# A change to a kernel

A Trainium2 kernel in Tile for eight cores. Each change is traced through the code before it is run; then its result is given, and at the end why.

## The inputs

From the reference program:

~~~python
D_MODEL = 1024
BATCH = 1
SEQ = 1024
DEPTH = 1
D_HEAD = 64
A_WIDTH = D_MODEL // 4
B_HEADS = (D_MODEL // 2) // D_HEAD
B_WIDTH = B_HEADS * D_HEAD
C_WIDTH = D_MODEL // 4
D_MIX = A_WIDTH + B_WIDTH + C_WIDTH
SPLIT_SIZES = (A_WIDTH, A_WIDTH, A_WIDTH,
               B_WIDTH, B_WIDTH, B_WIDTH,
               C_WIDTH, C_WIDTH)
IN_COLS = sum(SPLIT_SIZES)
DILATED_BRANCHES = ((128, 1), (512, 4), (2048, 16))
BLK = 128
NUM_BUCKETS = 32
MAX_DISTANCE = 2048
SHORT_CONV = 3
CONFORMER_CONV = 31
FFN_CONV = 3
D_FF = ((8 * D_MODEL // 3 + 127) // 128) * 128
EPS = 1e-6
NEG = -1e30
kernel_name = 'hybrid_shortconv_dilatedattn_conformer_trunk'
_drawn_inputs = setup_float32
def setup_float32(seed: int = 0) -> dict:
    key = jax.random.key(0)
    ks = jax.random.split(key, 20)
    f32 = jnp.float32
    def nrm(k, shape, scale):
        return jax.random.normal(k, shape, f32) * scale
    return {
        'x': nrm(ks[0], (BATCH, SEQ, D_MODEL), 1.0),
        'norm_mix_g': 1.0 + nrm(ks[1], (DEPTH, D_MODEL), 0.02),
        'w_in': nrm(ks[2], (DEPTH, D_MODEL, IN_COLS), D_MODEL ** -0.5),
        'conv_a_w': nrm(ks[3], (DEPTH, SHORT_CONV, A_WIDTH), SHORT_CONV ** -0.5),
        'conv_c_w': nrm(ks[4], (DEPTH, CONFORMER_CONV, C_WIDTH), CONFORMER_CONV ** -0.5),
        'conv_c_b': nrm(ks[5], (DEPTH, C_WIDTH), 0.02),
        'ln_c_g': 1.0 + nrm(ks[6], (DEPTH, C_WIDTH), 0.02),
        'ln_c_b': nrm(ks[7], (DEPTH, C_WIDTH), 0.02),
        'out_norm_g': 1.0 + nrm(ks[8], (DEPTH, D_MIX), 0.02),
        'w_out': nrm(ks[9], (DEPTH, D_MIX, D_MODEL), D_MIX ** -0.5),
        'norm_ffn_g': 1.0 + nrm(ks[10], (DEPTH, D_MODEL), 0.02),
        'w_up': nrm(ks[11], (DEPTH, D_MODEL, 2 * D_FF), D_MODEL ** -0.5),
        'conv_f_w': nrm(ks[12], (DEPTH, FFN_CONV, 2 * D_FF), FFN_CONV ** -0.5),
        'w_down': nrm(ks[13], (DEPTH, D_FF, D_MODEL), D_FF ** -0.5),
        'rel_bias': nrm(ks[14], (NUM_BUCKETS, B_HEADS), 0.5),
        'final_g': 1.0 + nrm(ks[15], (D_MODEL,), 0.02),
    }
def setup_float32(seed=0):
    import zlib
    import numpy as np
    out = dict(_drawn_inputs(seed))
    spreads = {}
    factors = {'conv_c_b': 3.675,
     'ln_c_g': 5.919,
     'ln_c_b': 7.292,
     'out_norm_g': 3.947,
     'norm_ffn_g': 5.157,
     'final_g': 2.867}
    for name, (base, spread) in spreads.items():
        noise = np.random.default_rng([zlib.crc32(name.encode()), seed]).standard_normal(out[name].shape)
        drawn = base * np.exp(spread * noise) if base else spread * noise
        out[name] = __import__('jax').numpy.asarray(drawn.astype(out[name].dtype))
    for name, factor in factors.items():
        out[name] = (out[name] * factor).astype(out[name].dtype)
    return out
def setup_inputs():
    return {k: jnp.asarray(v).astype(jnp.bfloat16) for k, v in setup_float32(0).items()}
~~~

## The kernel

This version passes the check below. Parts that the changes do not touch are left out, as marked.

~~~python
import math
import ml_dtypes
import numpy as np
import concourse.bass as bass
import concourse.tile as tile
from concourse import mybir
BF = mybir.dt.bfloat16
F32 = mybir.dt.float32
AF = mybir.ActivationFunctionType
ALU = mybir.AluOpType
AX = mybir.AxisListType
NEG = -1e30
EPS = 1e-6
S = 1024
D = 1024
DFF = 2816
L1, L3 = 383, 255
def input_shard_spec():
    return {}
def _bucket(dist):
    d = np.maximum(dist, 1).astype(np.float32)
    large = 16 + (np.log(d / np.float32(16)) / np.float32(math.log(128.0)) * np.float32(16)).astype(np.int32)
    large = np.minimum(large, 31)
    return np.where(dist < 16, dist, large)
def _onehots():
    cols = []
    for dil in (1, 4):
        m = np.arange(L1)
        for rel in (255 - m, m - 127):
            cols.append((rel, (rel >= 0) & (rel <= 128), dil))
    m = np.arange(L1)
    m3 = np.arange(L3)
    for rel in (127 - m3, m3 - 127):
        cols.append((rel, (rel >= 0) & (rel % 2 == 0), 8))
    out = []
    for rel, ok, dil in cols:
        b = _bucket(np.maximum(rel, 0) * dil)
        a = np.zeros((33, rel.size), np.float32)
# ... lines 39 to 43 left out
        out.append(a)
    return out
def _consts():
    ident = np.eye(128, dtype=np.float32)
    p = np.arange(128)
    A2 = np.zeros((128, 4, 128), np.float32)
    for r in range(4):
        A2[p, r, 4 * (p % 32) + r] = 1
    A3 = np.zeros((128, 8, 128), np.float32)
    for i in range(8):
        A3[p, i, 8 * (p % 16) + i] = 1
    m2 = (p[:, None] // 32 == np.arange(4)[None]).astype(np.float32)
    m3 = (p[:, None] // 16 == np.arange(8)[None]).astype(np.float32)
    return np.concatenate(
        [ident, -ident, ident[::-1], A2.reshape(128, -1), A3.reshape(128, -1), m2, m3], axis=1
    ).astype(ml_dtypes.bfloat16)
def kernel(tc, ins, outs):
    nc = tc.nc
    out = outs[0]
    x = ins["x"][0]
    w_in = ins["w_in"][0].rearrange("(k p) n -> p k n", p=128)
    w_out = ins["w_out"][0]
# ... lines 66 to 71 stand in the diff
    hm = np.ones((8, 128), np.float32)
    hm[0] = 0
    hm_t = nc.inline_tensor(hm, name="c_hm")
    scr = nc.dram_tensor("c_scr", [1, ohw], BF)
    I32 = mybir.dt.int32
    pid = nc.sync.partition_id()
    from contextlib import ExitStack
    with ExitStack() as st:
        pool = st.enter_context(tc.sbuf_pool(name="main", bufs=1))
        psum = st.enter_context(tc.psum_pool(name="ps", bufs=6))
        psacc = st.enter_context(tc.psum_pool(name="psacc", bufs=1))
        early_cm = ExitStack()
        early = early_cm.enter_context(tc.sbuf_pool(name="early", bufs=1))
        def PS(shape, dt=F32, name="ps"):
            return psum.tile(shape, dt, name=name, tag="ps")
        rb = pool.tile([33, 1], BF, name="rb")
        nc.vector.memset(rb[32:33, :], 1.0)
        nc.sync.dma_start(out=rb[0:32, :], in_=ins["rel_bias"][:, bass.ds(pid, 1)])
        xts = []
        xT = early.tile([128, 8, 32 + S], BF, name="xT")
        vec = early.tile([70, 128], BF, name="vec")
        vecb = early.tile([24, 128], BF, name="vecb")
        cfl = pool.tile([44, 3, 128], BF, name="cf")
        gb8 = early.tile([8, 64], BF, name="gb8")
        VO = {}
        rows = [0, 0]
        def vrow(eng, which, nm, src, n):
            t = (vec, vecb)[which]
            r = rows[which]
            eng.dma_start(out=t[r : r + n, :], in_=src)
            VO[nm] = (which, r)
            rows[which] += n
        wqkv = early.tile([128, 8, 192], BF, name="wqkv")
        oht = early.tile([33, ohw], BF, name="oht")
        idn = pool.tile([128, 384], BF, name="idn")
        cst = early.tile([128, 1548], BF, name="cst")
        nc.scalar.dma_start(out=oht[:], in_=oh_t[:, :])
        nc.scalar.dma_start(out=idn[:], in_=cst_t[:, 0:384])
        ident = idn[:, 0:128]
# ... lines 111 to 118 left out
        def load_x(i):
            xt = early.tile([128, D], BF, name="xt", tag="xt", bufs=8)
            nc.sync.dma_start(out=xt[:], in_=x[128 * i : 128 * i + 128, :])
            xts.append(xt)
        for i in range(4):
            load_x(i)
        for j in range(3):
            nc.sync.dma_start(
                out=wqkv[:, :, 64 * j : 64 * j + 64],
                in_=w_in[:, :, bass.ds(pid * 64 + 768 + 512 * j, 64)],
            )
        for i in range(4, 8):
            load_x(i)
# ... lines 132 to 138 stand in the diff
        nc.vector.memset(ones[:, 1, :], 1.0 / 512)
        nc.vector.memset(ones[:, 2, :], 1.0 / 1024)
        one1 = pool.tile([128, 1], F32, name="one1")
        nc.vector.memset(one1[:], 1.0)
        nc.gpsimd.memset(xT[:, :, 0:32], 0.0)
        nc.gpsimd.memset(Rr[:, 0:32], 0.0)
        oT = [psacc.tile([128, 512], F32, name=f"oT{i}") for i in range(2)]
# ... lines 146 to 181 stand in the diff
        for kk in range(2):
            nc.sync.dma_start(out=w_a[:, 4 * kk : 4 * kk + 4, :], in_=w_in[:, 4 * kk : 4 * kk + 4, 0:768])
        vrow(nc.sync, 1, "lg", ins["ln_c_g"][0].rearrange("(h p) -> h p", p=128), 2)
        vrow(nc.sync, 1, "lb", ins["ln_c_b"][0].rearrange("(h p) -> h p", p=128), 2)
        nc.sync.dma_start(out=gb8[:], in_=ins["out_norm_g"][0, 256:768].rearrange("(h p) -> h p", p=64))
        dg = early.tile([128, 62, 128], BF, name="dg")
        P1 = early.tile([128, 8, 256], BF, name="P1")
        P2a = early.tile([128, 4, 256], BF, name="P2a")
        P2b = early.tile([128, 4, 128], BF, name="P2b")
        P3 = early.tile([128, 8, 128], BF, name="P3")
        qa = early.tile([65, S], BF, name="qa")
        ka = early.tile([65, S], BF, name="ka")
        vT = early.tile([64, S], BF, name="vT")
        dr = early.tile([65, 1024], F32, name="dr")
        num = early.tile([64, 1024], BF, name="num")
        woa = early.tile([128, 2, D], BF, name="woa")
        wob = early.tile([64, 8, D], BF, name="wob")
        woc = early.tile([128, 2, D], BF, name="woc")
        nc.sync.dma_start(out=wob[:], in_=w_out[256:768, :].rearrange("(k p) n -> p k n", p=64))
        vrow(nc.sync, 1, "goa", ins["out_norm_g"][0, 0:256].rearrange("(h p) -> h p", p=128), 2)
        vrow(nc.sync, 1, "goc", ins["out_norm_g"][0, 768:1024].rearrange("(h p) -> h p", p=128), 2)
# ... lines 203 to 208 left out
        def load_wup(t, c):
# ... lines 210 to 212 left out
            wup.append(t)
# ... lines 214 to 216 left out
        def vtrans(which):
            n = rows[which]
            vps = PS([128, n], BF, name="vps")
            nc.tensor.transpose(vps[:], (vec, vecb)[which][0:n, :], ident[0:n, 0:n])
            nc.vector.tensor_copy(vecT[which][:, 0:n], vps[:])
# ... lines 222 to 228 stand in the diff
        junk = early.tile([128, D], BF, name="junk")
        nc.gpsimd.memset(ka[64:65, :], 1.0)
        def xtile(i):
            tp = PS([128, 8, 128], BF, name="tp")
            for k in range(8):
# ... lines 234 to 244 stand in the diff
                    nc.tensor.matmul(
                        rp[:, j, :],
                        lhsT=rsb[:, w, 4 * n + j : 4 * n + j + 1].to_broadcast([128, 128]),
                        rhs=ident,
                        start=(w == 0),
# ... lines 250 to 287 stand in the diff
            nc.vector.tensor_tensor(hTo[:], hTo[:], ro[:].unsqueeze(1).to_broadcast([128, 8, 160]), op=ALU.mult)
            nc.vector.tensor_copy(xTo[:], xT[:, :, bass.ds(pdve + 30, 130)])
        Vb = []
        for b in range(3):
            vb = early.tile([128, 8, 128], BF, name=f"V{b}")
            nc.gpsimd.memset(vb[:, :, 64:128], 1.0)
            Vb.append(vb)
        def vtrans3(b):
            vp = PS([128, 8, 64], BF, name="vp")
            for i in range(8):
                if b == 0:
                    src = vT[:, 128 * i : 128 * i + 128]
                elif b == 1:
                    r, n = i // 2, i % 2
                    src = vT[:, 512 * n + r : 512 * n + 512 : 4]
                else:
                    src = vT[:, i : 1024 : 8]
                nc.tensor.transpose(vp[:, i, :], src, ident[0:64, 0:64])
            nc.scalar.copy(Vb[b][:, :, 0:64], vp[:])
        u = pool.tile([128, 2, 160], BF, name="u")
        def cproj(h):
            cp = PS([128, 2, 160], name="cp")
            for j in (1, 0):
                for k in range(8):
                    c = 256 * j + 128 * h
# ... lines 313 to 319 stand in the diff
            for j in range(3):
                c = 256 * j + 128 * h
                for k in range(8):
                    nc.tensor.matmul(ap[:, j, :], lhsT=w_a[:, k, c : c + 128], rhs=hTo[:, k, 28:160], start=(k == 0), stop=(k == 7))
            nc.scalar.copy(asb[:, h, :, :], ap[:])
        q64, k64 = qa[0:64, :], ka[0:64, :]
# ... lines 326 to 332 left out
        def score(dst, q, k, bias):
            nc.tensor.matmul(dst, lhsT=q, rhs=k, start=True, stop=False)
            nc.tensor.matmul(dst, lhsT=flip, rhs=bias, start=False, stop=True)
        def rmax(dst, src):
            nc.vector.tensor_reduce(dst, src, axis=AX.X, op=ALU.max)
        def qb(n):
            return q64[:, 128 * n : 128 * n + 128]
        def g1(n):
            sp = PS([128, 2, 256], name="sp")
            for j in range(2):
                score(sp[:, j, :], qb(n + j), k64[:, 128 * (n + j - 1) : 128 * (n + j + 1)], T1)
            rmax(m1[:, n : n + 2], sp[:])
        def g1e():
            sp = PS([128, 512], name="sp")
            score(sp[:, 0:256], qb(7), k64[:, 768:1024], T1)
            score(sp[:, 256:384], qb(0), k64[:, 0:128], T1[:, 128:256])
            rmax(m1[:, 7:8], sp[:, 0:256])
            rmax(m1[:, 0:1], sp[:, 256:384])
        def g2(rr):
            sp = PS([128, 2, 256], name="sp")
            for j in range(2):
                r = 2 * rr + j
                score(sp[:, j, :], q4[:, r, 128:256], k4[:, r, :], T2)
            rmax(m2[:, 1, 2 * rr : 2 * rr + 2], sp[:])
        def g2e():
            sp = PS([128, 4, 128], name="sp")
            for r in range(4):
                score(sp[:, r, :], q4[:, r, 0:128], k4[:, r, 0:128], T2[:, 128:256])
            rmax(m2[:, 0, :], sp[:])
        def g3(h):
            sp = PS([128, 4, 128], name="sp")
            for j in range(4):
# ... lines 365 to 373 stand in the diff
            X2[:],
            m2[:].rearrange("p n r -> p r n").unsqueeze(3).to_broadcast([128, 4, 2, 4]),
# ... lines 376 to 384 stand in the diff
            m3[:].unsqueeze(2).to_broadcast([128, 8, 8]),
# ... lines 386 to 423 stand in the diff
        nc.vector.tensor_copy(gbT[:], gbps[:])
        for h in range(8):
# ... lines 426 to 432 stand in the diff
            nc.gpsimd.tensor_scalar(ta[:], ah[:, 0:130], V("ca", h), None, op0=ALU.mult)
            for j in (1, 2):
                tb = pool.tile([128, 130], F32, name="tb", tag="tb", bufs=2)
# ... lines 436 to 523 stand in the diff
                n = 4 * bk + j
                nc.tensor.matmul(rps[:, j, :], lhsT=rdb[:, n : n + 1].to_broadcast([128, 64]), rhs=ident, start=True, stop=True)
            nc.vector.tensor_tensor(
                ysend[:, 4 * bk : 4 * bk + 4, 2:130],
                rps[:],
                num[:, 512 * bk : 512 * bk + 512].rearrange("p (s t) -> p s t", s=4),
# ... lines 530 to 537 stand in the diff
            inc = cc.remote_dma_broadcast_einops(yrecv[:], ysend[:], remote_sem=recv, rearrange="R p S f -> S p R f")
            cc.wait_inc(recv, inc, acquire=[yrecv[:]])
        ones256, ones512, ones1024 = ones[:, 0, :], ones[:, 1, :], ones[:, 2, :]
# ... lines 541 to 587 stand in the diff
            t = late.tile([128, 2, D], BF, name=f"wdn{c}")
            nc.sync.dma_start(out=t[:], in_=w_down[:, 2 * c : 2 * c + 2, :])
# ... lines 590 to 595 stand in the diff
            op = PS([128, nm, 130], name="op")
            for j in range(nm):
                ms = slice(128 * (m0 + j), 128 * (m0 + j) + 128)
                for h in range(2):
                    nc.tensor.matmul(op[:, j, :], lhsT=woa[:, h, ms], rhs=ya[:, h, :], start=(h == 0), stop=False)
                for h in range(2):
                    nc.tensor.matmul(op[:, j, :], lhsT=woc[:, h, ms], rhs=yc[:, h, :], start=False, stop=(h == 1))
            nc.vector.tensor_tensor(x2p[:, m0 : m0 + nm, :], op[:], xTo[:, m0 : m0 + nm, :], op=ALU.add)
        cfps = PS([128, 3, 64], BF, name="cfps")
        for j in range(3):
# ... lines 606 to 618 stand in the diff
            for j in range(nm):
                ms = slice(128 * (m0 + j), 128 * (m0 + j) + 128)
                for h in range(8):
                    nc.tensor.matmul(op[:, j, :], lhsT=wob[:, h, ms], rhs=yrecv[:, h, :], start=(h == 0), stop=(h == 7))
            ob3 = pool.tile([128, nm, 130], F32, name="ob3", tag="ob3", bufs=2)
            nc.vector.tensor_tensor(ob3[:], op[:], rbn[:].unsqueeze(1).to_broadcast([128, nm, 130]), op=ALU.mult)
            ms = slice(m0, m0 + nm)
            nc.vector.tensor_tensor(x2T[:, ms, :], ob3[:], x2p[:, ms, :], op=ALU.add)
# ... lines 627 to 639 stand in the diff
        for h in range(2):
            for k in range(4):
                nc.tensor.matmul(
                    dn[h][:, 128 * k : 128 * k + 128],
                    lhsT=x2T[:, 4 * h + k, 2:130],
                    rhs=ident,
                    start=(k == 0),
                    stop=False,
                    skip_group_check=True,
                )
        def down(m):
            for h in range(2):
                nc.tensor.matmul(
# ... lines 653 to 657 left out
                    skip_group_check=True,
                )
        for m in range(22):
            up = PS([128, 2, 130], name="up")
            cv = []
            for j in range(2):
                for k in range(8):
                    nc.tensor.matmul(up[:, j, :], lhsT=wup[m // 2][:, k, j, 128 * (m % 2) : 128 * (m % 2) + 128], rhs=h2T[:, k, :], start=(k == 0), stop=(k == 7))
                ci = 22 * j + m
                t = wk.tile([128, 128], F32, name=f"t{j}", tag=f"t{j}")
                nc.scalar.activation(t[:], up[:, j, 2:130], AF.Copy, scale=cfT[:, 2, ci : ci + 1])
                for q in (1, 0):
                    nc.vector.scalar_tensor_tensor(
                        t[:], up[:, j, q : q + 128], cfT[:, q, ci : ci + 1], t[:], op0=ALU.mult, op1=ALU.add
                    )
                cv.append(t)
            sg = wk.tile([128, 128], F32, name="sg", tag="sg")
            nc.scalar.activation(sg[:], cv[0][:], AF.Silu)
            nc.gpsimd.tensor_tensor(gT[:, m, :], sg[:], cv[1][:], op=ALU.mult)
            if m >= 6:
                down(m - 6)
        for m in range(16, 22):
            down(m)
        fs = pool.tile([128, 4], F32, name="fs")
        jk = late.tile([128, 512], BF, name="jk")
# ... lines 683 to 689 stand in the diff
                ob[:, 512 * h : 512 * h + 512], dn[h][:], fs[:, 3:4], gfin[:, 512 * h : 512 * h + 512], op0=ALU.mult, op1=ALU.mult
            )
        oall = pool.tile([128, 8, D], BF, name="oall", tag="gather")
        with tc.collective(replica_groups=groups, shared_outs=[oall[:]], sems=1) as cc:
# ... lines 694 to 697 left out
~~~

## The check

Each version is built for the chip and then run in the instruction-level simulator with its race detector on. The run must end, and the outputs must be finite and agree with the reference within bounds. A version can fail by a data race, a semaphore race, a deadlock, NaN or inf, wrong values, a read of memory that it has not written, or a refusal by the build. The simulator fills memory that was never written with NaN and refuses most reads of bytes that still belong to an earlier tile. Tile gives a tile its slot at its first write; tiles of one tag take their slots in the order in which the code first writes them, while other ready work may be reordered; a deadlock over slots is found when the kernel is built. The race detector takes semaphore waits and drains, with what follows from them, as order. Queue order serves between TensorE's matmuls and transposes, except in the row-tile case below; on another engine it does not order a compute instruction's write after an earlier compute instruction's read, whatever the distance. It also counts as data races, when nothing orders them, two engines on one PSUM bank and 32-partition quadrant, reads included; two matmuls from different row tiles of one tiling mode into one bank and quadrant; and two Pool instructions in which different Q7 cores both read or both write the same 16 partitions, the cores being counted from each operand's start partition. A wait on an engine's compute instruction covers its earlier compute instructions. Most reads of SBUF or PSUM bytes last written under another tensor's name are refused, padding included.

## Change 1, to the kernel above

~~~diff
--- before.py
+++ after.py
@@ -66,6 +66,7 @@
     w_up = ins["w_up"][0].rearrange("(k p) n -> p k n", p=128)
     w_down = ins["w_down"][0].rearrange("(k p) n -> p k n", p=128)
     oh = _onehots()
+    oh.append(np.zeros((33, -sum(a.shape[1] for a in oh) % 128), np.float32))
     ohw = sum(a.shape[1] for a in oh)
     oh_t = nc.inline_tensor(np.concatenate(oh, axis=1).astype(ml_dtypes.bfloat16), name="c_oh")
     cst_t = nc.inline_tensor(_consts(), name="c_cst")
@@ -132,7 +133,6 @@
         hmask = pool.tile([128, 1], F32, name="hmask")
         nc.sync.dma_start(out=hmask[:], in_=hm_t[bass.ds(pid, 1), :].rearrange("a p -> p a"))
         Rr = early.tile([128, 32 + S], F32, name="Rr")
-        bvec = early.tile([1, ohw], BF, name="bvec")
         ones = pool.tile([128, 4, 128], BF, name="ones")
         nc.vector.memset(ones[:, 3, :], 1.0)
         nc.vector.memset(ones[:, 0, :], 1.0 / 256)
@@ -146,36 +146,37 @@
         def warm(n):
             for _ in range(n):
                 nc.tensor.matmul(oT[0][:], lhsT=ones[:, 3, :], rhs=ones[:].rearrange("p a b -> p (a b)"), start=True, stop=True, skip_group_check=True)
-        warm(6)
-        def rsq(eng, dst, src, shape, nm, scale=1.0):
-            a = pool.tile(shape, F32, name=nm + "a", tag="rsqa")
-            t = pool.tile(shape, F32, name=nm + "t", tag="rsqt")
-            y = pool.tile(shape, F32, name=nm + "y", tag="rsqy")
-            eng.tensor_scalar(a[:], src, scale, EPS, op0=ALU.mult, op1=ALU.add)
-            eng.tensor_scalar(t[:].bitcast(I32), a[:].bitcast(I32), 1, None, op0=ALU.logical_shift_right)
-            eng.tensor_scalar(y[:].bitcast(I32), t[:].bitcast(I32), -1, 0x5F3759DF, op0=ALU.mult, op1=ALU.add)
-            for it in range(2):
-                eng.tensor_tensor(t[:], y[:], y[:], op=ALU.mult)
-                eng.scalar_tensor_tensor(t[:], t[:], -0.5, a[:], op0=ALU.mult, op1=ALU.mult)
-                eng.scalar_tensor_tensor(dst if it == 1 else y[:], t[:], 1.5, y[:], op0=ALU.add, op1=ALU.mult)
+        cmat = pool.tile([128, 2, 128], BF, name="cmat")
+        nc.gpsimd.memset(cmat[:, 1, :], -1.0 / 256)
+        mhalf = pool.tile([128, 4], F32, name="mhalf")
+        nc.gpsimd.memset(mhalf[:], -0.5)
+        MS = mybir.EngineType
+        ms1 = ExitStack()
+        ms1.enter_context(tc.manual_schedule(engines={MS.PE, MS.Activation, MS.DVE}))
+        warm(4)
         offs = np.cumsum([0] + [a.shape[1] for a in oh])
-        for o in range(0, ohw, 512):
-            n = min(512, ohw - o)
-            bp = PS([1, n], name="bp")
-            nc.tensor.matmul(bp[:], lhsT=rb[:], rhs=oht[:, o : o + n], start=True, stop=True)
-            nc.vector.tensor_copy(bvec[:, o : o + n], bp[:])
-        nc.gpsimd.dma_start(out=scr[:, :], in_=bvec[:])
+        nb = ohw // 128
+        bp = PS([128, nb], name="bp")
+        for b in range(nb):
+            nc.tensor.matmul(bp[:, b : b + 1], lhsT=oht[:, 128 * b : 128 * b + 128], rhs=rb[:], start=True, stop=True)
+        bvt = early.tile([128, nb], BF, name="bvt")
+        nc.vector.tensor_copy(bvt[:], bp[:])
+        bq = PS([nb, 128], BF, name="bq")
+        nc.tensor.transpose(bq[:], bvt[:], ident)
+        bvec = early.tile([nb, 128], BF, name="bvec")
+        nc.vector.tensor_copy(bvec[:], bq[:])
+        nc.gpsimd.dma_start(out=scr[:, :].rearrange("o (b p) -> (o b) p", p=128), in_=bvec[:])
         T12 = early.tile([128, 4, 256], BF, name="T12")
         T33 = early.tile([128, 2, 128], BF, name="T33")
-        nc.gpsimd.dma_start(out=T12[:], in_=bass.AP(scr, 0, [[1, 128], [L1, 4], [1, 256]]))
-        nc.gpsimd.dma_start(out=T33[:], in_=bass.AP(scr, int(offs[4]), [[1, 128], [L3, 2], [1, 128]]))
         T1, TT1, T2, TT2 = (T12[:, i, :] for i in range(4))
         T3, TT3 = (T33[:, i, :] for i in range(2))
         w_c = early.tile([128, 8, 512], BF, name="w_c")
         w_a = early.tile([128, 8, 768], BF, name="w_a")
-        nc.gpsimd.memset(w_c[0:1, 0, 0:1], 0.0)
         for kk in range(2):
             nc.sync.dma_start(out=w_c[:, 4 * kk : 4 * kk + 4, :], in_=w_in[:, 4 * kk : 4 * kk + 4, 2304:2816])
+            if kk == 0:
+                nc.sync.dma_start(out=T12[:], in_=bass.AP(scr, 0, [[1, 128], [L1, 4], [1, 256]]))
+                nc.sync.dma_start(out=T33[:], in_=bass.AP(scr, int(offs[4]), [[1, 128], [L3, 2], [1, 128]]))
         nc.sync.dma_start(out=cst[:], in_=cst_t[:, 384:1932])
         vrow(nc.sync, 1, "ca", ins["conv_a_w"][0].rearrange("j (h p) -> (j h) p", p=128), 6)
         vrow(nc.sync, 1, "cb", ins["conv_c_b"][0].rearrange("(h p) -> h p", p=128), 2)
@@ -222,7 +223,6 @@
         def V(nm, i=0):
             w, r = VO[nm]
             return vecT[w][:, r + i : r + i + 1]
-        vtrans(0)
         ss = pool.tile([128, 8], F32, name="ss")
         rs = pool.tile([128, 8], F32, name="rs")
         rsb = pool.tile([128, 2, 8], BF, name="rsb")
@@ -234,11 +234,13 @@
                 nc.tensor.transpose(tp[:, k, :], xts[i][:, 128 * k : 128 * k + 128], ident)
             nc.scalar.activation(junk[:], xts[i][:], AF.Square, accum_out=ss[:, i : i + 1])
             nc.vector.tensor_copy(xT[:, :, 32 + 128 * i : 160 + 128 * i], tp[:])
+        def rstd(n):
+            g = slice(4 * n, 4 * n + 4)
+            nc.gpsimd.tensor_scalar(rs[:, g], ss[:, g], 1.0 / D, EPS, op0=ALU.mult, op1=ALU.add)
+            nc.gpsimd.tensor_tensor(rs[:, g], rs[:, g], mhalf[:], op=ALU.pow)
+            nc.gpsimd.tensor_copy(rsb[:, 0, g], rs[:, g])
+            nc.gpsimd.tensor_tensor(rsb[:, 1, g], rs[:, g], rsb[:, 0, g], op=ALU.subtract)
         def rows_of_rstd(n):
-            g = slice(4 * n, 4 * n + 4)
-            rsq(nc.vector, rs[:, g], ss[:, g], [128, 4], f"rx{n}", 1.0 / D)
-            nc.vector.tensor_copy(rsb[:, 0, g], rs[:, g])
-            nc.vector.tensor_tensor(rsb[:, 1, g], rs[:, g], rsb[:, 0, g], op=ALU.subtract)
             rp = PS([128, 4, 128], name="rrp")
             for j in range(4):
                 for w in range(2):
@@ -250,38 +252,60 @@
                         stop=(w == 1),
                     )
             nc.scalar.copy(Rr[:, 32 + 512 * n : 544 + 512 * n], rp[:].rearrange("p j q -> p (j q)"))
-        def qkv(n):
+        zps, zvs = {}, {}
+        def zqk(n):
+            xs = slice(32 + 512 * n, 544 + 512 * n)
+            zps[n] = PS([128, 512], name="zqk")
+            for k in range(8):
+                nc.tensor.matmul(zps[n][:], lhsT=wqkv[:, k, 0:128], rhs=xT[:, k, xs], start=(k == 0), stop=(k == 7))
+        def zv(n):
+            xs = slice(32 + 512 * n, 544 + 512 * n)
+            zvs[n] = PS([64, 512], name="zv")
+            for k in range(8):
+                nc.tensor.matmul(zvs[n][:], lhsT=wqkv[:, k, 128:192], rhs=xT[:, k, xs], start=(k == 0), stop=(k == 7))
+        def evac(n):
             sl = slice(512 * n, 512 * n + 512)
             xs = slice(32 + 512 * n, 544 + 512 * n)
-            zp = PS([128, 512], name="zqk")
-            for k in range(8):
-                nc.tensor.matmul(zp[:], lhsT=wqkv[:, k, 0:128], rhs=xT[:, k, xs], start=(k == 0), stop=(k == 7))
-            zv = PS([64, 512], name="zv")
-            for k in range(8):
-                nc.tensor.matmul(zv[:], lhsT=wqkv[:, k, 128:192], rhs=xT[:, k, xs], start=(k == 0), stop=(k == 7))
-                if k == 3:
-                    rows_of_rstd(n)
-            nc.vector.scalar_tensor_tensor(qa[0:64, sl], zp[0:64, :], 0.125, Rr[0:64, xs], op0=ALU.mult, op1=ALU.mult)
-            nc.vector.tensor_tensor(ka[0:64, sl], zp[64:128, :], Rr[64:128, xs], op=ALU.mult)
-            nc.vector.tensor_tensor(vT[:, sl], zv[:], Rr[0:64, xs], op=ALU.mult)
-        for i in range(4):
-            xtile(i)
+            nc.vector.scalar_tensor_tensor(qa[0:64, sl], zps[n][0:64, :], 0.125, Rr[0:64, xs], op0=ALU.mult, op1=ALU.mult)
+            nc.vector.tensor_tensor(ka[0:64, sl], zps[n][64:128, :], Rr[64:128, xs], op=ALU.mult)
+            nc.vector.tensor_tensor(vT[:, sl], zvs[n][:], Rr[0:64, xs], op=ALU.mult)
+        xtile(0)
+        vtrans(0)
+        nc.vector.tensor_scalar(cmat[:, 0, :], ident, -1.0 / 256, None, op0=ALU.add)
         for k in range(8):
             nc.vector.tensor_scalar(wqkv[:, k, :], wqkv[:, k, :], V("g_mix", k), None, op0=ALU.mult)
-        for h in range(2):
-            for j in range(31):
+        for i in range(1, 4):
+            xtile(i)
+        dga = 0
+        def dgs(n):
+            nonlocal dga
+            for i in range(dga, dga + n):
+                h, j = i // 31, i % 31
                 nc.gpsimd.tensor_scalar(dg[:, 2 * j + h, :], ident, V("cc", 2 * j + h), 0.5, op0=ALU.mult, op1=ALU.mult)
+            dga += n
+        dgs(8)
+        rstd(0)
+        dgs(8)
+        zqk(0)
         xtile(4)
-        qkv(0)
-        for i in range(5, 8):
-            xtile(i)
-        qkv(1)
+        xtile(5)
+        zv(0)
+        rows_of_rstd(0)
+        xtile(6)
+        xtile(7)
+        rstd(1)
+        dgs(46)
+        evac(0)
+        zqk(1)
+        rows_of_rstd(1)
+        zv(1)
         pact = nc.scalar.partition_id() * 128
         pdve = nc.vector.partition_id() * 128
         hTo = early.tile([128, 8, 160], BF, name="hTo")
         xTo = pool.tile([128, 8, 130], BF, name="xTo")
         for k in range(8):
             nc.scalar.activation(hTo[:, k, :], xT[:, k, bass.ds(pact, 160)], AF.Copy, scale=V("g_mix", k))
+        evac(1)
         def own():
             ro = pool.tile([128, 160], BF, name="ro")
             nc.vector.tensor_copy(ro[:], Rr[:, bass.ds(pdve, 160)])
@@ -313,7 +337,7 @@
                     nc.tensor.matmul(cp[:, j, :], lhsT=w_c[:, k, c : c + 128], rhs=hTo[:, k, :], start=(k == 0), stop=(k == 7))
             th = pool.tile([128, 160], F32, name=f"sig{h}")
             nc.scalar.activation(th[:], cp[:, 1, :], AF.Tanh, scale=0.5)
-            nc.vector.scalar_tensor_tensor(u[:, h, :], th[:], 1.0, cp[:, 0, :], op0=ALU.add, op1=ALU.mult)
+            return lambda: nc.vector.scalar_tensor_tensor(u[:, h, :], th[:], 1.0, cp[:, 0, :], op0=ALU.add, op1=ALU.mult)
         asb = pool.tile([128, 2, 3, 132], BF, name="asb")
         def aproj(h):
             ap = PS([128, 3, 132], name="ap")
@@ -365,9 +389,18 @@
                 i = 4 * h + j
                 score(sp[:, j, :], q8[:, i, :], k8[:, i, :], T3)
             rmax(m3[:, 4 * h : 4 * h + 4], sp[:])
+        uc = pool.tile([128, 2, 130], BF, name="uc")
+        cps = []
+        def conv(h, lo, hi):
+            if lo == 0:
+                cps.append(PS([128, 130], name="cvp"))
+            for j in range(lo, hi):
+                nc.tensor.matmul(cps[h][:], lhsT=dg[:, 2 * j + h, :], rhs=u[:, h, j : j + 130], start=(j == 0), stop=(j == 30))
+            if hi == 31:
+                nc.scalar.activation(uc[:, h, :], cps[h][:], AF.Identity, bias=V("cb", h))
         g2(0)
+        g2(1)
         own()
-        g2(1)
         g2e()
         X2 = pool.tile([128, 4, 2, 4], BF, name="X2")
         nc.vector.tensor_tensor(
@@ -376,9 +409,9 @@
             mk2.unsqueeze(1).unsqueeze(1).to_broadcast([128, 4, 2, 4]),
             op=ALU.mult,
         )
-        cproj(0)
         g3(0)
         g3(1)
+        u0 = cproj(0)
         X3 = pool.tile([128, 8, 8], BF, name="X3")
         nc.vector.tensor_tensor(
             X3[:],
@@ -386,38 +419,39 @@
             mk3.unsqueeze(1).to_broadcast([128, 8, 8]),
             op=ALU.mult,
         )
-        cproj(1)
         g1(1)
+        u1 = cproj(1)
         g1(3)
+        u0()
+        g1(5)
         aproj(0)
-        g1(5)
         g1e()
+        vtrans(1)
         mp = PS([128, 16], name="mp")
         for r in range(4):
             nc.tensor.matmul(mp[:, 0:8], lhsT=A2[:, r, :], rhs=X2[:, r, :, :], start=(r == 0), stop=(r == 3))
         for i in range(8):
             nc.tensor.matmul(mp[:, 8:16], lhsT=A3[:, i, :], rhs=X3[:, i, :], start=(i == 0), stop=(i == 7))
-        aproj(1)
         mj = pool.tile([128, 8], BF, name="mj")
         nc.vector.tensor_tensor(mj[:], mp[:, 0:8], m1[:], op=ALU.max)
         nc.vector.tensor_tensor(mj[:], mp[:, 8:16], mj[:], op=ALU.max)
+        conv(0, 0, 8)
+        rp = [PS([128, 512], name="rp") for _ in range(2)]
         for n in range(2):
-            rp = PS([128, 512], name="rp")
             for j in range(4):
                 nc.tensor.matmul(
-                    rp[64:65, 128 * j : 128 * j + 128],
+                    rp[n][64:65, 128 * j : 128 * j + 128],
                     lhsT=mj[:, 4 * n + j : 4 * n + j + 1],
                     rhs=negid,
                     start=True,
                     stop=True,
                 )
-            if n == 0:
-                nc.vector.tensor_copy(qa[64:65, 0:512], rp[64:65, :])
-            else:
-                nc.scalar.copy(qa[64:65, 512:1024], rp[64:65, :])
+        nc.vector.tensor_copy(qa[64:65, 0:512], rp[0][64:65, :])
+        nc.scalar.copy(qa[64:65, 512:1024], rp[1][64:65, :])
+        u1()
+        conv(0, 8, 31)
         for b in range(3):
             vtrans3(b)
-        vtrans(1)
         gbps = PS([64, 8], BF, name="gbps")
         nc.tensor.transpose(gbps[:], gb8[:], ident[0:8, 0:8])
         gbT = pool.tile([64, 8], F32, name="gbT")
@@ -426,7 +460,7 @@
             nc.vector.tensor_scalar(wob[:, h, :], wob[:, h, :], gbT[:, h : h + 1], None, op0=ALU.mult)
         ya = pool.tile([128, 2, 130], BF, name="ya")
         yaf = pool.tile([128, 2, 130], F32, name="yaf")
-        for h in range(2):
+        def apath(h):
             ah = pool.tile([128, 132], F32, name=f"ah{h}")
             nc.gpsimd.tensor_tensor(ah[:], asb[:, h, 2, :], asb[:, h, 0, :], op=ALU.mult)
             ta = pool.tile([128, 130], F32, name=f"ta{h}")
@@ -436,88 +470,87 @@
                 nc.gpsimd.tensor_scalar(tb[:], ah[:, j : j + 130], V("ca", 2 * j + h), None, op0=ALU.mult)
                 nc.gpsimd.tensor_tensor(ta[:], ta[:], tb[:], op=ALU.add)
             nc.gpsimd.tensor_tensor(yaf[:, h, :], asb[:, h, 1, 2:132], ta[:], op=ALU.mult)
+        apath(0)
         qf4 = qa[:].rearrange("p (s r) -> p r s", r=4)
         kf4 = ka[:].rearrange("p (s r) -> p r s", r=4)
         qf8 = qa[:].rearrange("p (s r) -> p r s", r=8)
         kf8 = ka[:].rearrange("p (s r) -> p r s", r=8)
-        for kk in range(4):
+        first = [True, True]
+        def pv(bank, dst, v, p, last=False):
+            nc.tensor.matmul(dst, lhsT=v, rhs=p, start=first[bank], stop=last, skip_group_check=True)
+            first[bank] = False
+        o4 = [t[:].rearrange("p (s r) -> p r s", r=4) for t in oT]
+        o8 = [t[:].rearrange("p (s r) -> p r s", r=8) for t in oT]
+        def s1(kk):
             sp = PS([128, 2, 256], name="sp")
             for j in range(2):
                 kb = 2 * kk + j
                 w = 256 if kb < 7 else 128
-                score(
-                    sp[:, j, 0:w],
-                    ka[:, 128 * kb : 128 * kb + 128],
-                    qa[:, 128 * kb : 128 * kb + w],
-                    TT1[:, 0:w],
-                )
+                score(sp[:, j, 0:w], ka[:, 128 * kb : 128 * kb + 128], qa[:, 128 * kb : 128 * kb + w], TT1[:, 0:w])
             if kk < 3:
                 nc.scalar.activation(P1[:, 2 * kk : 2 * kk + 2, :], sp[:], AF.Exp)
             else:
                 nc.scalar.activation(P1[:, 6, :], sp[:, 0, :], AF.Exp)
                 nc.scalar.activation(P1[:, 7, 0:128], sp[:, 1, 0:128], AF.Exp)
-        for rr in range(2):
+        def v1(kk):
+            for kb in (2 * kk, 2 * kk + 1):
+                for j in range(2 if kb < 7 else 1):
+                    q = kb + j
+                    pv(q // 4, oT[q // 4][:, 128 * (q % 4) : 128 * (q % 4) + 128], Vb[0][:, kb, :], P1[:, kb, 128 * j : 128 * j + 128])
+        def s2(rr):
             sp = PS([128, 2, 256], name="sp")
             for j in range(2):
                 r = 2 * rr + j
                 score(sp[:, j, :], kf4[:, r, 0:128], qf4[:, r, :], TT2)
             nc.scalar.activation(P2a[:, 2 * rr : 2 * rr + 2, :], sp[:], AF.Exp)
-        sp = PS([128, 4, 128], name="sp")
-        for r in range(4):
-            score(sp[:, r, :], kf4[:, r, 128:256], qf4[:, r, 128:256], TT2[:, 0:128])
-        nc.scalar.activation(P2b[:], sp[:], AF.Exp)
-        for h in range(2):
+        def v2(rr):
+            for r in (2 * rr, 2 * rr + 1):
+                pv(0, o4[0][:, r, :], Vb[1][:, 2 * r, :], P2a[:, r, 0:128])
+                pv(1, o4[1][:, r, :], Vb[1][:, 2 * r, :], P2a[:, r, 128:256])
+        def s2b():
+            sp = PS([128, 4, 128], name="sp")
+            for r in range(4):
+                score(sp[:, r, :], kf4[:, r, 128:256], qf4[:, r, 128:256], TT2[:, 0:128])
+            nc.scalar.activation(P2b[:], sp[:], AF.Exp)
+        def v2b():
+            for r in range(4):
+                pv(1, o4[1][:, r, :], Vb[1][:, 2 * r + 1, :], P2b[:, r, :])
+        def s3(h):
             sp = PS([128, 4, 128], name="sp")
             for j in range(4):
                 i = 4 * h + j
                 score(sp[:, j, :], kf8[:, i, :], qf8[:, i, :], TT3)
             nc.scalar.activation(P3[:, 4 * h : 4 * h + 4, :], sp[:], AF.Exp)
-        first = [True, True]
-        def pv(bank, dst, v, p, last=False):
-            nc.tensor.matmul(dst, lhsT=v, rhs=p, start=first[bank], stop=last, skip_group_check=True)
-            first[bank] = False
-        for kb in range(8):
-            for j in range(2 if kb < 7 else 1):
-                q = kb + j
-                pv(q // 4, oT[q // 4][:, 128 * (q % 4) : 128 * (q % 4) + 128], Vb[0][:, kb, :], P1[:, kb, 128 * j : 128 * j + 128])
-        o4 = [t[:].rearrange("p (s r) -> p r s", r=4) for t in oT]
-        for r in range(4):
-            pv(0, o4[0][:, r, :], Vb[1][:, 2 * r, :], P2a[:, r, 0:128])
-            pv(1, o4[1][:, r, :], Vb[1][:, 2 * r, :], P2a[:, r, 128:256])
-            pv(1, o4[1][:, r, :], Vb[1][:, 2 * r + 1, :], P2b[:, r, :])
-        o8 = [t[:].rearrange("p (s r) -> p r s", r=8) for t in oT]
-        for bk in range(2):
-            for i in range(8):
-                pv(bk, o8[bk][:, i, :], Vb[2][:, i, :], P3[:, i, 64 * bk : 64 * bk + 64], last=(i == 7))
-        uc = pool.tile([128, 2, 130], BF, name="uc")
-        cps = []
-        def conv(h, lo, hi):
-            if lo == 0:
-                cps.append(PS([128, 130], name="cvp"))
-            for j in range(lo, hi):
-                nc.tensor.matmul(cps[h][:], lhsT=dg[:, 2 * j + h, :], rhs=u[:, h, j : j + 130], start=(j == 0), stop=(j == 30))
-            if hi == 31:
-                nc.scalar.activation(uc[:, h, :], cps[h][:], AF.Identity, bias=V("cb", h))
+        def v3(h):
+            for bk in range(2):
+                for i in range(4 * h, 4 * h + 4):
+                    pv(bk, o8[bk][:, i, :], Vb[2][:, i, :], P3[:, i, 64 * bk : 64 * bk + 64], last=(i == 7))
+        ev = [(s1, v1, 0), (s1, v1, 1), (s1, v1, 2), (s1, v1, 3), (s2, v2, 0), (s2, v2, 1), (lambda _: s2b(), lambda _: v2b(), 0), (s3, v3, 0), (s3, v3, 1)]
+        for i, (a, _, k) in enumerate(ev):
+            a(k)
+            if i >= 2:
+                ev[i - 2][1](ev[i - 2][2])
+        aproj(1)
+        apath(1)
+        for _, b, k in ev[-2:]:
+            b(k)
         ysend = pool.tile([64, 8, 130], BF, name="ysend")
         yrecv = pool.tile([64, 8, 130], BF, name="yrecv")
         nc.vector.memset(ysend[:, 0, 0:2], 0.0)
         rdb = pool.tile([128, 8], BF, name="rdb")
         dps = PS([128, 8], name="dps")
-        conv(0, 0, 6)
+        nc.vector.tensor_copy(dr[64:65, 0:512], oT[0][64:65, :])
+        nc.scalar.copy(dr[64:65, 512:1024], oT[1][64:65, :])
+        nc.scalar.copy(num[:, 0:512], oT[0][0:64, :])
+        nc.vector.tensor_copy(num[:, 512:1024], oT[1][0:64, :])
+        conv(1, 0, 8)
         for bk in range(2):
-            sl = slice(512 * bk, 512 * bk + 512)
-            if bk == 0:
-                nc.vector.tensor_copy(dr[64:65, sl], oT[bk][64:65, :])
-                nc.vector.tensor_copy(num[:, sl], oT[bk][0:64, :])
-            else:
-                nc.scalar.copy(dr[64:65, sl], oT[bk][64:65, :])
-                nc.scalar.copy(num[:, sl], oT[bk][0:64, :])
             for j in range(4):
                 n = 4 * bk + j
                 nc.tensor.matmul(dps[:, n : n + 1], lhsT=dr[64:65, 128 * n : 128 * n + 128], rhs=one1[64:65, :], start=True, stop=True)
-            with nc.allow_low_precision("the product is rounded to bf16"):
-                nc.vector.reciprocal(rdb[:, 4 * bk : 4 * bk + 4], dps[:, 4 * bk : 4 * bk + 4])
-            conv(0, 6 + 6 * bk, 12 + 6 * bk)
+        with nc.allow_low_precision("the product is rounded to bf16"):
+            nc.vector.reciprocal(rdb[:], dps[:])
+        conv(1, 8, 14)
         for bk in range(2):
             rps = PS([64, 4, 128], name="rps")
             for j in range(4):
@@ -530,8 +563,8 @@
                 op=ALU.mult,
             )
         nc.vector.tensor_copy(ysend[:, 1:8, 0:2], ysend[:, 0:7, 128:130])
-        conv(0, 18, 31)
-        conv(1, 0, 31)
+        conv(1, 14, 31)
+        ms1.close()
         groups = [list(range(8))]
         with tc.collective(replica_groups=groups, shared_outs=[yrecv[:]], sems=1) as cc:
             (recv,) = cc.sems
@@ -541,47 +574,31 @@
         def colsum(dst, lhsT, rhs3, n):
             for h in range(n):
                 nc.tensor.matmul(dst, lhsT=lhsT, rhs=rhs3[:, h, :], start=(h == 0), stop=(h == n - 1))
-        sq3 = pool.tile([128, 2, 130], BF, name="sq3")
-        nc.scalar.activation(sq3[:], yaf[:], AF.Square)
-        vp4 = PS([128, 130], name="vp4")
-        colsum(vp4[:], ones256, sq3, 2)
-        ra = pool.tile([128, 130], F32, name="ra")
-        rsq(nc.vector, ra[:], vp4[:], [128, 130], "ra")
-        for h in range(2):
-            nc.vector.scalar_tensor_tensor(ya[:, h, :], yaf[:, h, :], V("goa", h), ra[:], op0=ALU.mult, op1=ALU.mult)
-        mup = PS([128, 130], name="mup")
-        colsum(mup[:], ones256, uc, 2)
-        du = pool.tile([128, 2, 130], F32, name="du")
-        for h in range(2):
-            nc.vector.scalar_tensor_tensor(du[:, h, :], mup[:], -1.0, uc[:, h, :], op0=ALU.mult, op1=ALU.add)
-        sq2 = pool.tile([128, 2, 130], BF, name="sq2")
-        nc.scalar.activation(sq2[:], du[:], AF.Square)
-        vp2 = PS([128, 130], name="vp2")
-        colsum(vp2[:], ones256, sq2, 2)
-        rc = pool.tile([128, 130], F32, name="rc")
-        rsq(nc.vector, rc[:], vp2[:], [128, 130], "rc")
-        yc = pool.tile([128, 2, 130], BF, name="yc")
-        ec = pool.tile([128, 2, 130], F32, name="ec")
-        for h in range(2):
-            nc.vector.tensor_tensor(du[:, h, :], du[:, h, :], rc[:], op=ALU.mult)
-            nc.vector.tensor_scalar(du[:, h, :], du[:, h, :], V("lg", h), V("lb", h), op0=ALU.mult, op1=ALU.add)
-        nc.scalar.activation(ec[:], du[:], AF.Tanh, scale=0.5)
-        nc.vector.tensor_scalar(ec[:], ec[:], 0.5, 0.5, op0=ALU.mult, op1=ALU.add)
-        nc.vector.tensor_tensor(du[:], ec[:], du[:], op=ALU.mult)
-        nc.scalar.activation(sq2[:], du[:], AF.Square)
-        vp3 = PS([128, 130], name="vp3")
-        colsum(vp3[:], ones256, sq2, 2)
-        rsq(nc.vector, rc[:], vp3[:], [128, 130], "rd")
-        for h in range(2):
-            nc.vector.scalar_tensor_tensor(yc[:, h, :], du[:, h, :], V("goc", h), rc[:], op0=ALU.mult, op1=ALU.mult)
-        sqb = pool.tile([64, 8, 130], BF, name="sqb", tag="sq")
-        nc.vector.tensor_tensor(sqb[:], yrecv[:], yrecv[:], op=ALU.mult)
+        onec = pool.tile([128, 3], BF, name="onec")
+        nc.vector.memset(onec[:, 0:1], 1.0 / 256)
+        nc.vector.memset(onec[:, 1:2], 1.0 / 512)
+        nc.vector.memset(onec[:, 2:3], 1.0 / 1024)
+        mid = pool.tile([2, 2], BF, name="mid")
+        nc.vector.tensor_scalar(mid[:], ident[0:2, 0:2], hmask[0:2, :], None, op0=ALU.mult)
+        def row_rstd(nm, sq, n, col, kp=128, halo=None):
+            st_ = PS([128, 2], name=nm + "s")
+            for c, t in ((0, 2), (1, 0)):
+                for h in range(n):
+                    nc.tensor.matmul(st_[:, c : c + 1], lhsT=sq[:, h, t : t + 128], rhs=onec[0:kp, col : col + 1], start=(h == 0), stop=(h == n - 1))
+            sb_ = pool.tile([128, 2], F32, name=nm + "b")
+            nc.vector.tensor_scalar(sb_[:], st_[:], EPS, None, op0=ALU.add)
+            r_ = pool.tile([128, 2], BF, name=nm + "r")
+            nc.gpsimd.tensor_tensor(r_[:], sb_[:], mhalf[:, 0:2], op=ALU.pow)
+            rp_ = PS([128, 130], name=nm + "p")
+            nc.tensor.matmul(rp_[:, 2:130], lhsT=r_[:, 0:1].to_broadcast([128, 128]), rhs=ident, start=True, stop=True)
+            nc.tensor.matmul(rp_[:, 0:2], lhsT=r_[0:2, 1:2].to_broadcast([2, 128]), rhs=halo if halo is not None else ident[0:2, 0:2], start=True, stop=True)
+            return rp_
         early_cm.close()
         late = st.enter_context(tc.sbuf_pool(name="late", bufs=1, reuse_waits="tile"))
         for c in range(2, 11):
             t = late.tile([128, 8, 2, 256], BF, name=f"wup{c}")
             if c == 4:
-                nc.vector.tensor_copy(t[0:64, 0, 0, 0:1], sqb[:, 0, 0:1])
+                nc.gpsimd.tensor_copy(t[0:64, 0, 0, 0:1], yrecv[:, 0, 0:1])
             load_wup(t, c)
         wdn = []
         for c in range(11):
@@ -590,6 +607,35 @@
             wdn.append(t)
         gfin = late.tile([128, D], BF, name="gfin")
         nc.sync.dma_start(out=gfin[:], in_=ins["final_g"][:].unsqueeze(0).to_broadcast([128, D]))
+        cen = PS([128, 2, 130], name="cen")
+        for h in range(2):
+            for g in range(2):
+                nc.tensor.matmul(cen[:, h, :], lhsT=cmat[:, 0, :] if g == h else cmat[:, 1, :], rhs=uc[:, g, :], start=(g == 0), stop=(g == 1))
+        sq2 = pool.tile([128, 2, 130], BF, name="sq2")
+        nc.scalar.activation(sq2[:], cen[:], AF.Square)
+        du = pool.tile([128, 2, 130], F32, name="du")
+        for h in range(2):
+            nc.vector.tensor_scalar(du[:, h, :], cen[:, h, :], V("lg", h), None, op0=ALU.mult)
+        rc = row_rstd("rc", sq2, 2, 0)
+        nc.vector.tensor_tensor(du[:], du[:], rc[:].unsqueeze(1).to_broadcast([128, 2, 130]), op=ALU.mult)
+        ec = pool.tile([128, 2, 130], F32, name="ec")
+        for h in range(2):
+            nc.vector.tensor_scalar(du[:, h, :], du[:, h, :], V("lb", h), None, op0=ALU.add)
+        nc.scalar.activation(ec[:], du[:], AF.Tanh, scale=0.5)
+        nc.vector.tensor_scalar(ec[:], ec[:], 0.5, 0.5, op0=ALU.mult, op1=ALU.add)
+        nc.vector.tensor_tensor(du[:], ec[:], du[:], op=ALU.mult)
+        nc.scalar.activation(sq2[:], du[:], AF.Square)
+        rd = row_rstd("rd", sq2, 2, 0)
+        yc = pool.tile([128, 2, 130], BF, name="yc")
+        for h in range(2):
+            nc.vector.scalar_tensor_tensor(yc[:, h, :], du[:, h, :], V("goc", h), rd[:], op0=ALU.mult, op1=ALU.mult)
+        sq3 = pool.tile([128, 2, 130], BF, name="sq3")
+        nc.scalar.activation(sq3[:], yaf[:], AF.Square)
+        ra = row_rstd("ra", sq3, 2, 0)
+        for h in range(2):
+            nc.vector.scalar_tensor_tensor(ya[:, h, :], yaf[:, h, :], V("goa", h), ra[:], op0=ALU.mult, op1=ALU.mult)
+        sqb = pool.tile([64, 8, 130], BF, name="sqb", tag="sq")
+        nc.vector.tensor_tensor(sqb[:], yrecv[:], yrecv[:], op=ALU.mult)
         x2p = pool.tile([128, 8, 130], F32, name="x2p")
         for m0 in (0, 3, 6):
             nm = min(3, 8 - m0)
@@ -606,13 +652,12 @@
             nc.tensor.transpose(cfps[:, j, 0:44], cfl[:, j, :], ident[0:44, 0:44])
         cfT = pool.tile([128, 3, 44], F32, name="cfT")
         nc.vector.tensor_copy(cfT[:], cfps[:, :, 0:44])
-        vp5 = PS([128, 130], name="vp5")
-        colsum(vp5[:], ones512[0:64, :], sqb, 8)
+        rb_ = row_rstd("rb", sqb, 8, 1, kp=64)
         rbn = pool.tile([128, 130], F32, name="rbn")
+        nc.scalar.copy(rbn[:], rb_[:])
         x2T = pool.tile([128, 8, 130], BF, name="x2T")
         sqf = pool.tile([128, 8, 130], BF, name="sqf", tag="sq")
         xg = pool.tile([128, 8, 130], BF, name="xg")
-        rsq(nc.vector, rbn[:], vp5[:], [128, 130], "rb")
         for m0 in (0, 3, 6):
             nm = min(3, 8 - m0)
             op = PS([128, nm, 130], name="op")
@@ -627,13 +672,11 @@
             nc.vector.tensor_tensor(sqf[:, ms, :], x2T[:, ms, :], x2T[:, ms, :], op=ALU.mult)
             for j in range(nm):
                 nc.scalar.mul(xg[:, m0 + j, :], x2T[:, m0 + j, :], V("gf", m0 + j))
-        vp6 = PS([128, 130], name="vp6")
-        colsum(vp6[:], ones1024, sqf, 8)
-        rfb = pool.tile([128, 130], BF, name="rfb")
-        rsq(nc.vector, rfb[:], vp6[:], [128, 130], "rf")
-        nc.vector.tensor_scalar(rfb[:, 0:2], rfb[:, 0:2], hmask[:], None, op0=ALU.mult)
+        rf = row_rstd("rf", sqf, 8, 2, halo=mid[:])
         h2T = pool.tile([128, 8, 130], BF, name="h2T")
-        nc.vector.tensor_tensor(h2T[:], xg[:], rfb[:].unsqueeze(1).to_broadcast([128, 8, 130]), op=ALU.mult)
+        for h in range(2):
+            ks = slice(4 * h, 4 * h + 4)
+            nc.vector.tensor_tensor(h2T[:, ks, :], xg[:, ks, :], rf[:].unsqueeze(1).to_broadcast([128, 4, 130]), op=ALU.mult)
         gT = late.tile([128, 22, 128], BF, name="gT")
         dn = [psacc.tile([128, 512], F32, name=f"oT{i}") for i in range(2)]
         wk = st.enter_context(tc.sbuf_pool(name="wk", bufs=4))
@@ -683,7 +726,8 @@
         for h in range(2):
             nc.scalar.activation(jk[:], dn[h][:], AF.Square, accum_out=fs[:, h : h + 1])
         nc.vector.tensor_tensor(fs[:, 2:3], fs[:, 0:1], fs[:, 1:2], op=ALU.add)
-        rsq(nc.vector, fs[:, 3:4], fs[:, 2:3], [128, 1], "fin", 1.0 / D)
+        nc.vector.tensor_scalar(fs[:, 2:3], fs[:, 2:3], 1.0 / D, EPS, op0=ALU.mult, op1=ALU.add)
+        nc.gpsimd.tensor_tensor(fs[:, 3:4], fs[:, 2:3], mhalf[:, 0:1], op=ALU.pow)
         ob = late.tile([128, D], BF, name="ob")
         for h in range(2):
             nc.vector.scalar_tensor_tensor(
~~~

### Trace

1. Hunks in diff order.
- `oh.append(...)` pads the one-hot columns; `bvec` and `rsq` go.
- `cmat`, `mhalf` are new; `manual_schedule` fixes PE, ACT and DVE order until `ms1.close()`.
- The bias table goes through `bp`, `bvt`, `bq`, `bvec`, `scr`; the `T12`/`T33` loads move to the sync queue.
- `rstd` uses Pool `pow`; `qkv` splits into `zqk`, `zv`, `evac`; `dg` is built in pieces.
- `cproj` returns a deferred `u` write; the `g*`, `aproj`, `conv`, `vtrans(1)` calls are reordered.
- Score and PV work is interleaved through `ev`; the `oT` evacuation is split crosswise.
- `row_rstd` replaces `rsq` and `colsum`; its work follows `early_cm.close()`; the `wup4` gate moves to Pool.
- The tail uses `mid`, two halves of `h2T`, and a Pool `pow` for `fs`.

2. Bias table. Widths are 4*383 + 2*255 = 2042; `-2042 % 128` = 6, so `ohw` = 2048 and `nb` = 16. `bp[:, b:b+1]` takes lhsT [33,128] and rhs `rb` [33,1]. `bvt` [128,16] transposes to `bq` [16,128], bf16 in and out. Row b holds entries 128b to 128b+127, matching `"o (b p) -> (o b) p"`. The largest T12 index is 127+3*383+255 = 1531; T33's is 1532+127+255+127 = 2041. Both are inside 2048, and `offs[4]` is still 1532. Does the queue change lose the order of write and read on `scr`? The Trainium skill's DMA page orders two DMAs only by a completion semaphore, on one queue or two; the edge comes from Tile's tracking of `scr`. On the sync queue, what precedes T12 (x, `wqkv`, half of `w_c`) does not need T12, and `bvec` needs only `rb`, `oht` and `ident`, loaded before it. No cycle arises there.

3. PSUM slots under fixed order: "ps" has six, "psacc" two, eight banks. In the first phase PE goes tp0, vps, tp1-3, zqk0, tp4, tp5, zv0, rrp0, tp6, tp7, zqk1, rrp1, zv1. `evac(0)` on DVE follows the copy of tp7, so zqk0 and zv0 stay live across tp6 and tp7. At tp7 the held tiles are zqk0, zv0, perhaps rrp0, and tp6: with tp7 five at most, since tp4 and tp5 are freed by DVE copies earlier in DVE order. A strict ring would put tp7 on zqk0's slot (bp is 0, zqk0 is 1, tp7 is 1) and lock up, because zqk0 is freed behind tp7's copy. Slots are taken from a free pool, however, so tp7 takes tp4's. rrp0 is freed by an ACT copy behind Squares 4 and 5, which need only `xts`.

4. Middle phase. `cp` of `cproj(0)` lives to `u0()`, which follows `g1(3)`'s rmax; between them come sp of g1(1), cp1, sp of g1(3): four. cp1 lives to `u1()`, after the copy of `rp[0]`. When PE writes `rp[1]`, live are cp1, cps[0], rp[0], rp[1]: four. mp is freed by the two `mj` ops, which precede on DVE and whose result the `rp` matmuls read. `conv(0, 0, 8)` needs `u[:, 0]`, written by `u0()` earlier; `conv(0, 8, 31)` does not need `u1`. `conv(1, ...)` comes after `u1()`, and `cps[1]` is appended second, so the index fits. No over-subscription.

5. Do readers of `V` come after their transpose? "cc" and "g_mix" make 62+8 = 70 rows of `vec`, and `vtrans(0)` precedes the `wqkv` scaling and `dgs`. "cb" is read when `conv(0, 8, 31)` ends, after `vtrans(1)`; "ca" is read in `apath(0)`, later still. `dgs` runs 8+8+46 = 62, the whole of `dg`. The `vecT` lines are left out, but `V("gf")` was already read after the early pool closed, so that later position is not new in kind.

6. PV accumulation. Bank 0's first matmul is kb=0, start. Bank 1's first is kb=3, j=1, q=4, start, clearing the bank's bits; q=5 at kb=4 then finds its bits clear and overwrites, and q=4 at kb=4 adds. v2, v2b and v3 come after all of v1: `ev` runs v1(3) at i=5 and v2(0) at i=6. P1[:, 7, 128:256] is never written, and kb=7 has j=0 only, so it is never read. `conv` tiles use other banks.

7. Could the crosswise evacuation collide? DVE reads `oT[0][64:65]` (quadrant 2) and ACT reads `oT[0][0:64]` (quadrants 0, 1), one after the other, since Tile serializes same-bank accesses of two engines within a tile; on `oT[1]` the same with roles swapped. The PSUM page says different quadrants of one bank run clean. `dr` halves are columns 0:512 and 512:1024 at partition 64, and `num` is complete in both halves. At this stage cps[1], dps and two rps make four slots.

8. `row_rstd`. `st_[:, 0]` sums tokens 2:130 on partitions; `st_[:, 1]` sums 0:128, of which partitions 0 and 1 are used. The second start clears bits of a finished column, not its data. Every partition and column of `st_` is written before DVE reads it. `rp_[:, 2:130]` becomes the rstd row by identity, `rp_[:, 0:2]` by K=2 with `ident[0:2, 0:2]`: out[m, n] = r[n]. Both matmuls begin at row 0, so no second row tile shares the bank. For "rb", kp=64 matches `sqb`'s 64 partitions, scale 1/512. Operands are bf16 on both sides.

9. Engine rules. Among the new steps, Pool's `sb_`, `rs`, `mhalf` and `fs` are all SBUF from partition 0, so the cores match among these. DVE reads at most one PSUM tensor: `du` with `rc`, `du` with `rd`, `yaf` with `ra`, `xg` with `rf`; `rbn` is copied to SBUF before it meets PSUM `op`. Whether Pool `pow` into bf16 meets a builder check the Trainium skill does not say; it is not a reduction.

10. Tile names: `row_rstd("rd")` makes "rdb", which is also the name of the reciprocal tile. If they share a slot, the earlier one's last reader is the rps matmuls, well before; the later tile is written in full before it is read. Harmless.

11. Values. `cmat[:, 0, :]` is I - 1/256; 255/256 fits bf16's eight bits, so the centring is exact in its weights. LayerNorm becomes (cen*lg)*rc + lb, equal to the old order. `mid` is identity times `hmask`, so core 0's halo is zeroed as before. The bf16 rstd costs about 0.2 percent; `rfb` was already bf16. -0.5 power after EPS matches rsqrt.

12. The `wup4` gate. Pool now writes `t`, and the later `pow` calls stand behind it. Would it wait for `wob` or `woa`, which need those `pow` results? Laid out in code order, early offsets put `woa` near 109 KB, while wup4 covers 16 to 24 KB: `xT`'s end and the loads after it, all finished before `ysend`. The copy waits only for `yrecv`. The `wdn` tiles that reach `woa` are sync DMAs, with only loads and the final store behind them. Space shrinks: `bvec` loses about 3.8 KB and the rsq tiles 1.5 KB, against under 1.5 KB added.

13. Weighing: no certain fault was found. The riskiest new access is tp7's slot under fixed order while zqk0 waits for `evac(0)`, closed by the DVE copies of tp4 and tp5 standing ahead of it. Remaining doubts are a builder check on `pow` and a slot lock in the fixed region. The forecast is that it passes.

Verdict before the run: it passes the check (chance of passing: 77 in 100).

### Result

The version passed the check.

## Why change 1 passed

A near version read memory that it had not written, or went out of bounds:

~~~text
concourse.bass_interp.WorkerFailure: Worker process crashed during simulation: 1 (exit code 1), 2 (exit code 1), 3 (exit code 1), 4 (exit code 1), 5 (exit code 1), 6 (exit code 1), 7 (exit code 1), 8 (exit code 1)
Worker 1 raised RuntimeError: Attempt to read data for sbuf tensor asb_492 (id: 62) accessed memory that's uninitialized
(The other workers' errors are in this exception's `raised`, and on stderr.)
~~~

From that version to this one:

~~~diff
--- before.py
+++ after.py
@@ -461,5 +461,5 @@
         ya = pool.tile([128, 2, 130], BF, name="ya")
         yaf = pool.tile([128, 2, 130], F32, name="yaf")
-        for h in range(2):
+        def apath(h):
             ah = pool.tile([128, 132], F32, name=f"ah{h}")
             nc.gpsimd.tensor_tensor(ah[:], asb[:, h, 2, :], asb[:, h, 0, :], op=ALU.mult)
@@ -471,4 +471,5 @@
                 nc.gpsimd.tensor_tensor(ta[:], ta[:], tb[:], op=ALU.add)
             nc.gpsimd.tensor_tensor(yaf[:, h, :], asb[:, h, 1, 2:132], ta[:], op=ALU.mult)
+        apath(0)
         qf4 = qa[:].rearrange("p (s r) -> p r s", r=4)
         kf4 = ka[:].rearrange("p (s r) -> p r s", r=4)
@@ -531,4 +532,5 @@
                 ev[i - 2][1](ev[i - 2][2])
         aproj(1)
+        apath(1)
         for _, b, k in ev[-2:]:
             b(k)
~~~

The near version broke at the move of `aproj(1)`. `asb[:, 1, ...]` is written only by its `nc.scalar.copy(asb[:, h, :, :], ap[:])`, and this change puts that call after the `ev` loop. The A-branch arithmetic reads `asb[:, h, 2, :]`, `asb[:, h, 0, :]` and `asb[:, h, 1, 2:132]` on Pool. Tile derives dependencies from accesses in the order in which the code writes them, so a read written before the copy has no producer to wait for.

The version keeps this right by turning `for h in range(2):` into `def apath(h):`, with `apath(0)` after `aproj(0)` and `apath(1)` directly after `aproj(1)`.

The near version kept the loop ahead of the `ev` work. Its h=1 trip therefore read the second half of `asb` before any write, and all eight workers stopped; worker 1's message reads "sbuf tensor asb_492 (id: 62) accessed memory that's uninitialized". The message names the tensor, not the instruction; the likely reader is the first multiply of trip h=1. The deciding rule is the message's and the check's: most reads of SBUF bytes never written are refused, this one among them.

On a chip. No chip run of this version is shown, and a pass in the simulator leaves that open.

The trace in hindsight. No step decided it: the trace never tested the real risk. Step 1 lists `aproj` as reordered, and step 5 says "ca" is read in `apath(0)`, but no step asks whether `aproj(1)` writes `asb` before `apath(1)` reads it.

Step 3's "bp is 0, zqk0 is 1, tp7 is 1" holds when read as slots of a ring of six. In code order the tiles are bp 0, bq 1, tp0 2, vps 3, tp1 to tp3 4 to 6, zqk0 7, tp4 8, tp5 9, zv0 10, rrp0 11, tp6 12, tp7 13: modulo six both zqk0 and tp7 are 1, as the step says. Step 3's "free pool" is supported by the Tile scheduler.

Step 12's layout assumes that the left-out lines add no early tile. The result settles the open doubts over Pool `pow` and slot locks.

To carry over. When a producer call such as `aproj(1)` is moved later in a Tile kernel, check that every read of its bytes, including those in a loop over both halves, is written after it in the code.
